# A change to a kernel

A Trainium2 kernel in Tile. Each change is traced through the code before it is run; then its result is given, and at the end why.

## The inputs

From the reference program:

~~~python
D_MODEL = 1024
BATCH = 1
SEQ = 2048
DEPTH = 2
GRID_W = 64
CHUNK = 128
Q_BLOCK = 128
D_A = D_MODEL // 2
H_A = 8
HD_A = D_A // H_A
D_B = D_MODEL // 2
HEAD_DIM = 64
H_B = D_B // HEAD_DIM
KV_HEADS = 2
Q_PER_KV = H_B // KV_HEADS
D_KV = KV_HEADS * HEAD_DIM
ROPE_AXIS_DIM = HEAD_DIM // 2
ROPE_THETA = 10000.0
EPS = 1e-6
SPLITS = (D_A, D_A, D_A, D_B, D_KV, D_KV, D_B)
D_IN = sum(SPLITS)
D_MIX = D_A + D_B
kernel_name = "hybrid_gmlp_axial_gqa_encoder"
_drawn_inputs = setup_inputs
def setup_inputs(seed: int = 0) -> dict:
    key = jax.random.key(seed)
    ks = jax.random.split(key, 12)
    f32 = jnp.float32
    x = jax.random.normal(ks[0], (BATCH, SEQ, D_MODEL), f32)
    w_in = jax.random.normal(ks[1], (DEPTH, D_MODEL, D_IN), f32) * D_MODEL ** -0.5
    w_out = jax.random.normal(ks[2], (DEPTH, D_MIX, D_MODEL), f32) * D_MIX ** -0.5
    pre_g = 1.0 + 0.05 * jax.random.normal(ks[3], (DEPTH, D_MODEL), f32)
    post_g = 1.0 + 0.05 * jax.random.normal(ks[4], (DEPTH, D_MODEL), f32)
    ln_a_g = 1.0 + 0.05 * jax.random.normal(ks[5], (DEPTH, D_A), f32)
    ln_a_b = 0.02 * jax.random.normal(ks[6], (DEPTH, D_A), f32)
    spatial_w = jax.random.normal(ks[7], (DEPTH, H_A, CHUNK, CHUNK), f32) * CHUNK ** -0.5
    spatial_b = 1.0 + 0.05 * jax.random.normal(ks[8], (DEPTH, H_A, CHUNK), f32)
    q_norm_g = 1.0 + 0.05 * jax.random.normal(ks[9], (DEPTH, HEAD_DIM), f32)
    k_norm_g = 1.0 + 0.05 * jax.random.normal(ks[10], (DEPTH, HEAD_DIM), f32)
    return {"x": x, "w_in": w_in, "w_out": w_out, "pre_g": pre_g, "post_g": post_g,
            "ln_a_g": ln_a_g, "ln_a_b": ln_a_b, "spatial_w": spatial_w, "spatial_b": spatial_b,
            "q_norm_g": q_norm_g, "k_norm_g": k_norm_g}
def setup_inputs(seed=0):
    import zlib
    import numpy as np
    out = dict(_drawn_inputs(seed))
    spreads = {}
    factors = {'ln_a_b': 3.579, 'q_norm_g': 8.0, 'k_norm_g': 8.0}
    for name, (base, spread) in spreads.items():
        noise = np.random.default_rng([zlib.crc32(name.encode()), seed]).standard_normal(out[name].shape)
        drawn = base * np.exp(spread * noise) if base else spread * noise
        out[name] = __import__('jax').numpy.asarray(drawn.astype(out[name].dtype))
    for name, factor in factors.items():
        out[name] = (out[name] * factor).astype(out[name].dtype)
    return out
~~~

## The kernel

This version passes the check below. Parts that the changes do not touch are left out, as marked.

~~~python
from contextlib import ExitStack
import concourse.bass as bass
import concourse.tile as tile
from concourse import bass_utils, mybir
from concourse.bass import ds, ts
from concourse.masks import make_identity
from concourse._compat import with_exitstack
F32 = mybir.dt.float32
F32R = mybir.dt.float32r
F16 = mybir.dt.float16
I32 = mybir.dt.int32
AF = mybir.ActivationFunctionType
ALU = mybir.AluOpType
AX = mybir.AxisListType
PSUM = bass.MemoryType.PSUM
DRAM = bass.MemoryType.DRAM
P = 128
D = 1024
ND = D // P
GRP = 512
TPG = GRP // P
NH = 8
HD = 64
NKV = 2
EPS = 1e-6
WB = 256
VW = 2 * HD + 2
VN = 2 * HD + 1
C_U, C_VA, C_GA, C_Q, C_K, C_GB = 0, 512, 1024, 1536, 2048, 2304
RSQRT_MAGIC = float(0x5F3759DF)
# ... lines 31 to 33 left out
NORM_SCALE = -8192.0 / D ** 0.5
W_SPREAD = 2.0 ** -28
# ... lines 36 to 38 left out
def encoder(ctx: ExitStack, tc, x, w_in, w_out, pre_g, post_g, ln_a_g, ln_a_b,
# ... lines 40 to 44 left out
    NG = S // GRP
    HN = 2
    NQ = NH // NKV
    const = ctx.enter_context(tc.tile_pool(name="const", bufs=1))
# ... lines 49 to 52 left out
    lay = ctx.enter_context(tc.tile_pool(name="lay", bufs=1))
    small = ctx.enter_context(tc.tile_pool(name="small", bufs=2))
    psum = ctx.enter_context(tc.tile_pool(name="psum", bufs=1, space=PSUM))
    dram = ctx.enter_context(tc.tile_pool(name="dram", bufs=1, space=DRAM))
    def big_t(shape, name, dt=F32R):
        return big.tile(shape, dt, name=name, tag="big")
    def w_t(shape, name, dt=F32R):
        return wp.tile(shape, dt, name=name, tag="w")
    def f_t(name, n=GRP, dt=F32):
        return fp.tile([P, n], dt, name=name, tag="f")
    def row_t(name, shape=(P, D), dt=F32):
        return rowp.tile(list(shape), dt, name=name, tag="row")
    def ps_t(name):
        return psum.tile([P, GRP], F32, name=name, tag="ps", bufs=8)
# ... lines 67 to 71 left out
            def f(*args, **kw):
                return tc.keep_in_program_order(call(*args, **kw))
            return f
    PE, ACT, DVE, POOL = Pinned(nc.tensor), Pinned(nc.scalar), Pinned(nc.vector), Pinned(nc.gpsimd)
    SP = Pinned(nc.sync)
    ident = const.tile([P, P], F32, name="ident")
    make_identity(nc, ident)
    ones = const.tile([P, P], F32, name="ones")
    nc.vector.memset(ones, 1.0)
    ones1 = ones[0:1]
    junk = const.tile([P, GRP], mybir.dt.bfloat16, name="junk")
# ... lines 83 to 85 left out
    gb_d = [dram.tile([P, TPG, NH * HD], F32, name=f"gb_d{g}") for g in range(NG)]
# ... lines 87 to 94 left out
    def rsqrt_steps(ms, n, tag, v):
        y = small.tile([P, n], F32, name="rs_y", tag=f"rs_y{tag}")
        t = small.tile([P, n], F32, name="rs_t", tag=f"rs_t{tag}")
        steps = [lambda: v.tensor_scalar(y.bitcast(I32), ms.bitcast(I32), -0.5, RSQRT_MAGIC, ALU.mult, ALU.add)]
        for _ in range(3):
            steps += [lambda: v.tensor_tensor(t, y, y, ALU.mult),
                      lambda: v.scalar_tensor_tensor(t, t, -0.5, ms, ALU.mult, ALU.mult),
                      lambda: v.scalar_tensor_tensor(y, t, 1.5, y, ALU.add, ALU.mult)]
        return y, steps
    def rsqrt_row_steps(ss, z, tag, v, eps=D * EPS):
        m = small.tile([P, 1], F32, name="rs_m", tag=f"rs_m{tag}")
        t = small.tile([P, 1], F32, name="rs_t", tag=f"rs_t{tag}")
        steps = [lambda: v.tensor_scalar(m, ss[:, 0:1], ss[:, 1:2], eps, ALU.add, ALU.add),
                 lambda: v.tensor_scalar(z.bitcast(I32), m.bitcast(I32), -0.5, RSQRT_MAGIC, ALU.mult, ALU.add)]
        for c in (-3.0, -12.0, -768.0):
            steps += [lambda: v.tensor_scalar(t, z, z, m, ALU.mult, ALU.mult),
                      lambda c=c: v.tensor_scalar(z, t, c, z, ALU.add, ALU.mult)]
        return steps
    def rsqrt_rows(parts, v, eps=D * EPS):
        z, steps = rsqrt_rows_steps(parts, v, eps)
# ... lines 115 to 123 stand in the diff
            steps += [lambda: v.tensor_tensor(t, z, z, ALU.mult),
                      lambda: v.tensor_tensor(t, t, m, ALU.mult),
                      lambda c=c: v.scalar_tensor_tensor(z, t, c, z, ALU.add, ALU.mult)]
        return z, steps
    def rsqrt(ms, n, tag):
        y, steps = rsqrt_steps(ms, n, tag, nc.vector)
        for f in steps:
            f()
        return y
    def top_scale(e, total, v, top):
# ... lines 134 to 136 left out
        v.tensor_scalar(ei, ei, float(97 << 23), top, ALU.max, ALU.min)
    class Obj:
        pass
    class Background:
        def __init__(self):
            self.now = 0
            self.jobs = []
            self.most = 4
        def add(self, delay, f):
            self.jobs.append((self.now + delay, f))
            self.jobs.sort(key=lambda j: j[0])
        def tick(self):
            self.now += 1
            for _ in range(self.most):
                if self.jobs and self.jobs[0][0] <= self.now:
                    self.jobs.pop(0)[1]()
        def flush(self):
            while self.jobs:
                self.jobs.pop(0)[1]()
    bg = Background()
    turned = {}
    PASSES = ((0, 0), (0, 1), (1, 0))
    class Project:
        def __init__(self, l):
            self.l = l
            self.g_col = None
            self.opening = l == 0
        def norm_col(self):
            self.g_col = lay.tile([P, ND], F32, name="g_col")
            nc.sync.dma_start(self.g_col, pre_g[self.l].rearrange("(d p) -> p d", p=P))
        def norm_row(self):
            self.g_col = lay.tile([P, ND], F32, name="g_col")
            self.g_row = f_t("fa")[0:ND, 0:P]
            SP.dma_start(self.g_row, pre_g[self.l].rearrange("(d p) -> d p", p=P))
        def norm_turn(self):
            ps = ps_t("pt")
            PE.transpose(ps[:, 0:ND], self.g_row, ident[0:ND, 0:ND])
# ... lines 174 to 179 stand in the diff
                def load(i, raw=raw, c=C_GB + n * WB, queue=SP):
# ... lines 181 to 187 stand in the diff
            raw = big_t([P, 2, ND, WB], "w_big", F32)
            for n in range(2):
                self.fill_w(raw[:, n], [C_GB + n * WB])
            return [self.split_steps(w, raw[:, n]) for n, w in enumerate(self.w_first)]
        def columns(self):
            self.cols = lay.tile([P, 8], F32, name="cols")
            self.two, self.c, self.e, self.eps = [self.cols[:, i:i + 1] for i in range(4)]
            self.two_e, self.two_c = self.cols[:, 4:6], self.cols[:, 6:8]
            self.ysq = lay.tile([P, NG, 4], F32, name="ysq")
        def gains(self):
            l = self.l
            self.gain_q = lay.tile([P, 2, HD], F32, name="gain_q")
            self.gain_k = lay.tile([P, 2, HD], F32, name="gain_k")
# ... lines 201 to 206 left out
        def gain_steps(self, v):
            top = small.tile([P, 2], F32, name="g_top")
            e = small.tile([P, 1], F32, name="g_exp")
            inv = small.tile([P, 1], F32, name="g_inv")
# ... lines 211 to 224 left out
        def spatial_weights(self):
# ... lines 226 to 231 left out
            sq = small.tile([P, 4], F32, name="ws_sq", bufs=1)
            for hf in range(2):
                raw = f_t("fa")
# ... lines 235 to 243 left out
            def scale():
                nc.vector.tensor_scalar(sq[:, 2:3], sq[:, 0:1], sq[:, 1:2], W_SPREAD, ALU.add, ALU.mult)
                ps = ps_t("pe")
                PE.matmul(ps[:, 0:1], ones, sq[:, 2:3], start=True, stop=True)
                top_scale(sq[:, 2:3], ps[:, 0:1], nc.vector, float(157 << 23))
                nc.vector.tensor_scalar(sq[:, 3:4].bitcast(I32), sq[:, 2:3].bitcast(I32), -1.0, float(254 << 23),
                                        ALU.mult, ALU.add)
                nc.vector.tensor_scalar(self.lng, self.lng, sq[:, 3:4], 1.0 / V_SCALE, ALU.mult, ALU.mult)
            def split(hf):
                sl = slice(hf * GRP, (hf + 1) * GRP)
# ... lines 254 to 259 left out
            lnb = f_t("fb")
            nc.sync.dma_start(lnb, ln_a_b[l].partition_broadcast(P))
            sb = f_t("fc").rearrange("p (c i) -> p c i", c=4)
# ... lines 263 to 265 left out
            def bias():
                ps = ps_t("pt").rearrange("p (c i) -> p c i", c=4)
                for c in range(4):
                    for h in range(2):
                        e = (2 * c + h) * HD
                        PE.matmul(ps[h * HD:(h + 1) * HD, c], lnb[:, e:e + HD], wsT[:, 2 * e:2 * e + P],
                                  start=True, stop=True)
                nc.vector.tensor_tensor(self.zbias, ps, sb, ALU.add)
            bg.add(WS_DELAY + 14, bias)
        def load_w(self, cols):
            raw = w_t([P, ND, WB], "w_raw", F32)
            self.fill_w(raw, cols)
            return raw
        def fill_w(self, raw, cols):
            n = WB // len(cols)
# ... lines 281 to 311 stand in the diff
                ei = w.e.bitcast(I32)
# ... lines 313 to 333 stand in the diff
                    high(d)
                    low(d)
                return f
            w.high, w.low = high, low
            def rest():
                dve.tensor_scalar(inv.bitcast(I32), w.e.bitcast(I32), -1.0, float(254 << 23), ALU.mult, ALU.add)
                dve.tensor_scalar(w.u, inv, 1.0 / NORM_SCALE, None, ALU.mult)
                dve.tensor_scalar(w.hu, inv, 0.5 / NORM_SCALE, None, ALU.mult)
                dve.tensor_scalar(w.hu2, inv, inv, 0.5 / NORM_SCALE ** 2, ALU.mult, ALU.mult)
                dve.tensor_scalar(w.eps, w.e, w.e, EPS * NORM_SCALE ** 2, ALU.mult, ALU.mult)
                w.ready = True
            return [part(0), part(1), square, scale] + [piece(d) for d in range(ND)] + [rest]
        def split_w(self, raw, delay, pinned):
            w = Obj()
            steps = self.split_steps(w, raw, *((ACT, DVE) if pinned else (nc.scalar, nc.vector)))
            for f in steps[:3]:
                f()
            bg.add(delay, steps[3])
            for n, f in enumerate(steps[4:]):
                bg.add(delay + 2 + n, f)
            return w
        def hT_jobs(self, g):
            hT = big_t([P, 2, ND, GRP], "hT", F16)
# ... lines 357 to 359 left out
            parts = small.tile([P, TPG, 2], F32, name="ss_x", bufs=2)
            def load(j, queue=SP if self.l == 0 and g < 2 else nc.sync):
                if done:
                    src = h_d[(g - 1) * TPG + j]
                    xs[j] = xt = [f_t("x_h") for _ in range(2)]
                    for i in range(2):
                        nc.sync.dma_start(xt[i], src[:, i * GRP:(i + 1) * GRP])
                    return
                row = row_t("x_t")
                xs[j] = [row[:, 0:GRP], row[:, GRP:D]]
                queue.dma_start(row, x_src(self.l, g * TPG + j))
            def squares(j):
                junk = ps_t("sq")
                for i in range(2):
                    act.activation(junk, xs[j][i], AF.Square, accum_out=parts[:, j, i:i + 1])
            def scale(j, z):
                ACT.activation(xs[j][0], xs[j][0], AF.Copy, scale=z)
                POOL.tensor_scalar(xs[j][1], xs[j][1], z, None, ALU.mult)
            def chain(j):
                z = small.tile([P, 1], F32, name="rs_x", bufs=4)
                for f in rsqrt_row_steps(parts[:, j], z, "x", DVE):
                    f()
                return z
            def one(j):
                scale(j, chain(j))
            def chain_two(j):
                return rsqrt_rows(parts[:, j:j + 2], DVE)
            def two(j):
                z = chain_two(j)
                for n in range(2):
                    scale(j + n, z[:, n:n + 1])
            def turn(j, q):
                ps = ps_t("pt").rearrange("p (d t) -> p d t", d=4)
                for d in range(4):
                    PE.transpose(ps[:, d, :], xs[j][q][:, d * P:(d + 1) * P], ident)
                return ps
            turned[id(hT)] = set()
            def high(j, q, ps):
                ds4, sl = slice(4 * q, 4 * q + 4), slice(j * P, (j + 1) * P)
                act.copy(hT[:, 0, ds4, sl], ps)
            def low(j, q, ps):
                ds4, sl = slice(4 * q, 4 * q + 4), slice(j * P, (j + 1) * P)
                dve.tensor_tensor(hT[:, 1, ds4, sl], ps, hT[:, 0, ds4, sl], ALU.subtract)
                turned[id(hT)].add((j, q))
            def trans(j, q):
                def f():
                    ps = turn(j, q)
                    high(j, q, ps)
# ... lines 408 to 413 stand in the diff
        def proj_tok(self, hT, j, w, ps=None, c0=0):
            assert id(hT) not in turned or {(j, 0), (j, 1)} <= turned[id(hT)]
            if ps is None:
                ps = ps_t("pp")
            n = 0
            for a, b in (sorted(PASSES, key=lambda p: p[1]) if self.opening else PASSES):
                for d in range(ND):
                    PE.matmul(ps[:, c0:c0 + WB], hT[:, a, d, j * P:(j + 1) * P], w.hl[:, b, d, :],
                              start=(n == 0), stop=(n == 3 * ND - 1))
                    n += 1
                bg.tick()
            self.opening = False
            return ps
        def proj_ch(self, hT, w, c0):
            ps = ps_t("pp")
            n = 0
            for a, b in PASSES:
                for d in range(ND):
                    PE.matmul(ps, w.hl[:, b, d, c0:c0 + P], hT[:, a, d, :],
                              start=(n == 0), stop=(n == 3 * ND - 1))
                    n += 1
                    if n % 4 == 0:
                        bg.tick()
            return ps
        def rope_rows(self, g, gain):
# ... lines 439 to 441 left out
            nc.gpsimd.tensor_tensor(cs, cs, gain.unsqueeze(1).broadcast_to([P, TPG, 2, HD]), ALU.mult)
            return cs
        def norm_rope(self, banks, n, tb, eps):
            ms = small.tile([P, len(banks), 2, n], F32, name="ms_q", tag=f"ms_q{n}")
            for i, src in enumerate(banks):
                sq = f_t("fb").rearrange("p (t h d) -> p t h d", t=2, d=HD)[:, :, 0:n]
                nc.scalar.activation(sq, src, AF.Square)
                nc.vector.tensor_reduce(ms[:, i], sq, AX.X, ALU.add)
            msf = ms.rearrange("p b t h -> p (b t h)")
            nc.vector.tensor_scalar(msf, msf, 1.0 / HD, eps, ALU.mult, ALU.add)
            rs = rsqrt(msf, len(banks) * 2 * n, f"q{n}").rearrange("p (b t h) -> p b t h", t=2, h=n)
            outs = []
            for i, src in enumerate(banks):
                qn, t1, t2 = [f_t("fc").rearrange("p (t h d) -> p t h d", t=2, d=HD)[:, :, 0:n] for _ in range(3)]
                for t in range(2):
                    for h in range(n):
                        nc.scalar.activation(qn[:, t, h], src[:, t, h], AF.Copy, scale=rs[:, i, t, h:h + 1])
                tbi = tb[:, 2 * i:2 * i + 2]
                nc.vector.tensor_tensor(t1, qn, tbi[:, :, 0:1, :].broadcast_to([P, 2, n, HD]), ALU.mult)
                for c in range(0, HD, 32):
                    for lo, hi in ((c, c + 16), (c + 16, c)):
                        nc.vector.tensor_tensor(t2[:, :, :, lo:lo + 16], qn[:, :, :, hi:hi + 16],
                                                tbi[:, :, 1:2, lo:lo + 16].broadcast_to([P, 2, n, 16]), ALU.mult)
# ... lines 465 to 470 stand in the diff
                ps = self.proj_tok(hT, 2 * i, w)
                banks.append(self.proj_tok(hT, 2 * i + 1, w, ps, WB))
            return banks
        def do_kv(self, g, banks, w, tb):
            k_st, k_lo, v32, _ = self.kv
            b4 = [ps.rearrange("p (t h d) -> p t h d", t=2, d=HD) for ps in banks]
            for i, ps in enumerate(b4):
                t = g * TPG + 2 * i
                nc.scalar.activation(v32[:, t:t + 2], ps[:, :, 2:4], AF.Copy, scale=w.u)
            krs = self.norm_rope([ps[:, :, 0:2] for ps in b4], NKV, tb, w.eps)
            for i, kr in enumerate(krs):
                kk = f_t("kk").rearrange("p (n a d) -> p n a d", a=2, d=HD)
                for j in range(2):
                    nc.scalar.copy(kk[:, NKV * j:NKV * (j + 1)], kr[:, j].unsqueeze(2).broadcast_to([P, NKV, 2, HD]))
                    def trans(t=g * TPG + 2 * i + j, j=j, kk=kk):
                        pk = ps_t("pt")
                        for k in range(NKV):
                            PE.transpose(pk[:, k * P:(k + 1) * P], kk[:, NKV * j + k], ident)
                        pk = pk[:, 0:NKV * P].rearrange("p (k s) -> p k s", k=NKV)
                        tt = slice(t * P, (t + 1) * P)
                        nc.scalar.copy(k_st[:, :, tt], pk)
                        nc.vector.tensor_tensor(k_lo[0:HD, :, tt], pk[0:HD], k_st[0:HD, :, tt], ALU.subtract)
                    bg.add(KK_DELAY + 2 * (2 * i + j), trans)
        def do_q(self, g, banks, b, w, tb):
            qrs = self.norm_rope([ps.rearrange("p (t h d) -> p t h d", t=2, d=HD) for ps in banks], 4,
                                 tb, w.eps)
            for i, qr in enumerate(qrs):
                def trans(i=i, qr=qr):
# ... lines 499 to 504 left out
                    lo = f_t("fl", dt=F16)
                    nc.scalar.copy(hi, ps)
                    nc.vector.tensor_tensor(lo, ps, hi, ALU.subtract)
                    for a, part in enumerate((hi, lo)):
                        for h in range(2):
                            dst = q_d[g][b, a, 2 * i:2 * i + 2, :, h * 2 * P:(h + 1) * 2 * P]
# ... lines 511 to 519 left out
        def do_va(self, g, vs):
# ... lines 521 to 524 left out
            for j, vh in enumerate(vs):
# ... lines 526 to 532 left out
                def mix(s=s, j=j):
                    zt = f_t("fb").rearrange("p (c i) -> p c i", c=4)
                    pz = ps_t("pt").rearrange("p (c i) -> p c i", c=4)
                    parts = (s.hi, s.lo)
# ... lines 537 to 549 left out
        def do_gate(self, g, c, pg, pu, w):
# ... lines 551 to 553 left out
            th = f_t("fa")
# ... lines 555 to 563 left out
        def do_gb(self, g, banks, b, w):
            for i, ps in enumerate(banks):
                th = f_t("fa")
# ... lines 567 to 570 left out
        def scale_v(self):
            v32, v16 = self.kv[2:]
            top = small.tile([P, 1], F32, name="v_top")
            row = small.tile([1, 1], F32, name="v_row")
            e = small.tile([P, 1], F32, name="v_exp")
            def spread():
                nc.vector.tensor_reduce(top, v32.rearrange("p t k d -> p (t k d)"), AX.X, ALU.max,
                                        apply_absolute_value=True)
            def turn():
                ps = ps_t("pt")
                PE.transpose(ps[0:1, 0:P], top[:, 0:1], ident)
                nc.vector.tensor_reduce(row, ps[0:1, 0:P], AX.X, ALU.max)
# ... lines 583 to 585 left out
            def scale():
                nc.vector.tensor_copy(e, self.top[:, 0:1])
                ei = e.bitcast(I32)
                nc.vector.tensor_scalar(ei, ei, EXP_BITS, None, ALU.bitwise_and)
                nc.vector.tensor_scalar(ei, ei, float(97 << 23), None, ALU.max)
                nc.vector.tensor_scalar(ei, ei, -1.0, V_TOP, ALU.mult, ALU.add)
                nc.vector.tensor_scalar(self.two, e, 2.0, None, ALU.mult)
                self.scaled = True
            self.scaled = False
            def apply(i):
                def f():
                    t = slice(4 * i, 4 * i + 4)
                    hi = v16[:, t, :, HD:2 * HD]
                    nc.scalar.activation(hi, v32[:, t], AF.Copy, scale=e)
                    nc.vector.scalar_tensor_tensor(v16[:, t, :, 0:HD], v32[:, t], e, hi, ALU.mult, ALU.subtract)
                    nc.vector.memset(v16[:, t, :, 2 * HD:VW], 1.0)
# ... lines 602 to 608 left out
        def out_scale(self):
            sq = small.tile([P, ND], F32, name="wo_sq", bufs=1)
            for c in range(ND):
                o = Obj()
                def load(o=o, c=c):
                    o.row = row_t("wo_row")
                    nc.sync.dma_start(o.row, w_out[self.l, c * P:(c + 1) * P, :])
# ... lines 616 to 619 left out
            def add():
                nc.vector.tensor_reduce(self.e, sq, AX.X, ALU.add)
                nc.vector.tensor_scalar(self.e, self.e, W_SPREAD, None, ALU.mult)
            def scale():
                ps = ps_t("pe")
                PE.matmul(ps[:, 0:1], ones, self.e, start=True, stop=True)
                top_scale(self.e, ps[:, 0:1], nc.vector, float(157 << 23))
                self.scaled_out = True
# ... lines 628 to 630 left out
        def run(self, kv, first, last_jobs, first_wo):
# ... lines 632 to 635 left out
            def start(g):
# ... lines 637 to 642 left out
                for j in range(TPG):
                    if early:
                        bg.add((0, 1, 2, 5)[j], lambda j=j: jobs.load(j))
                    else:
                        jobs.load(j)
                if jobs.done:
                    for m in range(len(trans)):
# ... lines 650 to 652 left out
                for j in range(TPG):
                    bg.add(k + (5, 6, 8, 9)[j], lambda j=j: jobs.squares(j))
                for j in range(0, TPG, 2):
                    bg.add(k + 7 + 3 * j // 2, lambda j=j: jobs.two(j))
                for m in range(len(trans)):
# ... lines 658 to 660 left out
            cols = {"kv": [C_K], "va0": [C_VA], "va1": [C_VA + WB]}
            for b in range(2):
                cols[f"gb{b}"] = [C_GB + b * WB]
                cols[f"q{b}"] = [C_Q + b * WB]
            for c in range(4):
                cols[f"g{c}"] = [C_GA + c * P, C_U + c * P]
            w, raws = {"gb0": self.w_first[0], "gb1": self.w_first[1]}, {}
            def load(name):
                raws[name] = self.load_w(cols[name])
# ... lines 670 to 675 stand in the diff
                    pu = self.proj_ch(hTs[g], w[name], P)
                    self.do_gate(g, int(name[1]), pg, pu, w[name])
                    return
                if name == "va":
                    vs = []
                    for j in range(TPG):
                        ps = self.proj_tok(hTs[g], j, w["va0"])
                        self.proj_tok(hTs[g], j, w["va1"], ps, WB)
                        v = f_t("fv")
                        for b in range(2):
                            sl = slice(b * WB, (b + 1) * WB)
                            nc.scalar.activation(v[:, sl], ps[:, sl], AF.Copy, scale=w[f"va{b}"].u)
                        vs.append(v)
# ... lines 689 to 693 left out
                banks = self.banked(hTs[g], w[name])
                if name == "kv":
                    self.do_kv(g, banks, w[name], tb)
                elif name[0] == "q":
                    self.do_q(g, banks, int(name[1]), w[name], tb)
                else:
                    self.do_gb(g, banks, int(name[2]), w[name])
            order, todo = [], {}
            def before(*fs):
                todo.setdefault(len(order), []).extend(fs)
            def shift(name, nxt):
                before(lambda: split(name, W_DELAY))
                if nxt:
                    before(lambda: load(nxt))
            def calm():
                bg.most = 2
# ... lines 710 to 715 stand in the diff
            def finish_trans(g):
                while left[g]:
                    left[g].pop(0)()
            for g in gs:
                if g > 0:
                    shift(*(("kv", "q0"), ("q0", "va0"), ("va0", "va1"))[g - 1])
                    before(lambda g=g: finish_trans(g))
                if g == 1:
                    before(calm)
                if g + 1 < NG:
                    before(lambda g=g: start(g + 1))
                if g == 0:
                    if self.l == 0:
                        before(lambda: bg.add(8, lambda: (load("kv"), self.gains())))
                        before(lambda: bg.add(20, lambda: self.scale_gains(DVE)))
                    else:
                        before(lambda: load("kv"))
                order += [("gb0", g), ("gb1", g)]
# ... lines 734 to 782 left out
    def attend(l, kv, nxt):
        k_st, k_lo, _, v16 = kv
        wo = []
        pj = layers[l]
        g_post = None
        def wout_steps():
            assert pj.scaled_out
            wo.extend(big_t([P, 2, ND // 2, D], "wo", F16) for _ in range(2))
            def step(c, hf):
                def f():
                    if hf == 0:
                        step.raw = row_t("wo_raw")
                        nc.sync.dma_start(step.raw, w_out[l, c * P:(c + 1) * P, :])
                    raw = step.raw[:, hf * GRP:(hf + 1) * GRP]
                    hi, lo = [wo[c // 4][:, a, c % 4, hf * GRP:(hf + 1) * GRP] for a in range(2)]
                    ACT.activation(raw, raw, AF.Copy, scale=pj.e)
                    ACT.copy(hi, raw)
                    POOL.tensor_tensor(lo, raw, hi, ALU.subtract)
# ... lines 801 to 837 left out
        def max_row(u, dve):
            s = state[u]
            s.m = small.tile([P, NQ], F32, name="m_neg", bufs=3)
            dve.tensor_reduce(s.m, s.mx, AX.X, ALU.max, negate=True)
        def stack_max(u, pe, act, dve):
            s = state[u]
            t, kv = units[u]
            ps = ps_t("t2")
            pe.transpose(ps[0:NQ, 0:P], s.m, ident)
            for i in range(2):
                rows = small.tile([NQ, P], F16, name="m_rows", bufs=4)
                if i == 0:
                    hi = rows
                    act.activation(rows, ps[0:NQ, 0:P], AF.Copy, bias=EXP_SHIFT)
                else:
                    dve.scalar_tensor_tensor(rows, ps[0:NQ, 0:P], EXP_SHIFT, hi, ALU.add, ALU.subtract)
                nc.sync.dma_start(m_d[t][kv, i].rearrange("(h p) -> h p", p=P), rows)
        def finish(u):
            t, kv = units[u]
            s, tl = state[u], tiles[t]
            r = slice(kv * NQ * HD, (kv + 1) * NQ * HD)
            def heads(ap):
                return ap[:, r].rearrange("p (k h e) -> p h k e", k=2, h=2)
            def gate():
                if kv == 0:
                    tl.on = f_t("o_tok")
# ... lines 864 to 869 stand in the diff
            def mul():
                av = s.av[:, :, 0:HD].rearrange("p (h k) e -> p h k e", h=2)
                DVE.tensor_tensor(heads(tl.on), av, heads(tl.gb), ALU.mult)
            return gate, mul
        def turn_steps(t, cs):
            tl = tiles[t]
            def trans():
                tl.py = ps_t("py")
                for n, c in enumerate(cs):
                    PE.transpose(tl.py[:, n * P:(n + 1) * P], tl.on[:, c * P:(c + 1) * P], ident)
            def split():
                src = tl.py[:, 0:len(cs) * P].rearrange("p (c t) -> p c t", t=P)
                hi, lo = [tl.y[:, 4 + cs[0]:5 + cs[-1], a] for a in range(2)]
                ACT.copy(hi, src)
                DVE.tensor_tensor(lo, src, hi, ALU.subtract)
            return trans, split
        post_queue = []
        y_cols = small.tile([P, 8], F32, name="y_cols", bufs=1)
        def bounds():
            inv, tb = y_cols[:, 2:4], y_cols[:, 4:6]
            v = nc.vector
            v.tensor_scalar(inv.bitcast(I32), pj.two_e.bitcast(I32), -1.0, float(254 << 23), ALU.mult, ALU.add)
# ... lines 892 to 911 left out
        def load_y(s, t, raw=True):
# ... lines 913 to 923 left out
                def f():
                    if first and n == 0:
                        s.ps[hf] = ps_t("pout")
                    PE.matmul(s.ps[hf], s.y[:, c, a, :], wo[c // 4][:, b, c % 4, hf * GRP:(hf + 1) * GRP],
                              start=first and n == 0, stop=last and n == len(mms) - 1)
# ... lines 929 to 932 left out
        parts = [Obj() for _ in held]
# ... lines 934 to 938 left out
                    def f():
                        if hf == 0:
                            s.o = row_t("o_t")
                        ACT.copy(s.o[:, halves[hf]], s.ps[hf])
                        if hf == 1:
                            nc.sync.dma_start(a_d[j], s.o)
# ... lines 945 to 957 left out
                def f():
                    ACT.activation(junk, s.ps[hf], AF.Square, accum_out=s.ss[:, hf:hf + 1])
                    DVE.tensor_tensor(s.o[:, halves[hf]], s.ps[hf], g_post[:, halves[hf]], ALU.mult)
                    if hf == 1:
                        post_queue.extend(post_steps(s, t))
# ... lines 963 to 984 left out
        def gain_part(s, hf, engine):
            def gain(i):
                sl = slice(hf * GRP + i * WB, hf * GRP + (i + 1) * WB)
# ... lines 988 to 999 left out
        def last_steps():
            t = NT - 1
            s = tiles[t]
            trans, split = turn_steps(t, (2, 3))
# ... lines 1004 to 1009 left out
        def post_steps(s, t):
            def add(hf, z):
                DVE.scalar_tensor_tensor(s.o[:, halves[hf]], s.o[:, halves[hf]], z, s.x[:, halves[hf]],
                                         ALU.mult, ALU.add)
                if t == NT - 1:
                    nc.sync.dma_start(x_dst(l, t)[:, halves[hf]], s.o[:, halves[hf]])
# ... lines 1016 to 1019 left out
            chain = rsqrt_row_steps(s.ss, z, "o", DVE, pj.eps)
            steps = chain + [heavy(lambda: add(0, z)), heavy(lambda: add(1, z)), store]
            if nxt is not None and t < HN * TPG:
                ss = small.tile([P, 2], F32, name="ss_o", bufs=4)
                zh = small.tile([P, 1], F32, name="rs_o", bufs=4)
                def square(hf):
                    return lambda: ACT.activation(s.x[:, halves[hf]], s.o[:, halves[hf]], AF.Square,
                                                  accum_out=ss[:, hf:hf + 1])
                def scale(hf):
                    return heavy(lambda: DVE.tensor_scalar(s.x[:, halves[hf]], s.o[:, halves[hf]], zh, None, ALU.mult))
                def trans(q):
                    def f():
                        ps = ps_t("pt").rearrange("p (d t) -> p d t", d=4)
                        for d in range(4):
                            PE.transpose(ps[:, d, :], s.x[:, (4 * q + d) * P:(4 * q + d + 1) * P], ident)
                        ds4, sl = slice(4 * q, 4 * q + 4), slice(t * P, (t + 1) * P)
                        ACT.copy(nxt.first[:, 0, ds4, sl], ps)
                        DVE.tensor_tensor(nxt.first[:, 1, ds4, sl], ps, nxt.first[:, 0, ds4, sl], ALU.subtract)
# ... lines 1038 to 1048 left out
        steps = NQ * NG
# ... lines 1050 to 1119 left out
            tiles[t].gb = f_t("gb")
# ... lines 1121 to 1137 left out
        if nxt is not None:
            def first_rows():
                nxt.first = big_t([P, 2, ND, GRP], "hT", F16)
            def first_weights():
                steps, second = nxt.early_steps()
# ... lines 1143 to 1161 left out
        def turn_at(k, t, cs):
            trans, split = turn_steps(t, cs)
# ... lines 1164 to 1166 left out
            def f():
                nonlocal fill_to
                fill.extend(steps())
                fill_to = to
# ... lines 1171 to 1235 left out
        trans, split, mms, after, posts = last_steps()
# ... lines 1237 to 1241 left out
        if nxt is None:
# ... lines 1243 to 1248 left out
            for hf in range(2):
                if hf:
                    run(after[1])
                DVE.tensor_tensor(out_g[:, halves[hf]], s.o[:, halves[hf]], g_post[:, halves[hf]], ALU.mult)
# ... lines 1253 to 1256 left out
        for n, f in enumerate(gb_pieces):
            bg.add(1 + n, f)
        bg.add(2, trans)
        bg.add(2, split)
        bg.add(5, lambda: run(mms[0] + after[0] + gain_part(s, 0, POOL)))
        bg.add(8, lambda: run(mms[1] + after[1] + gain_part(s, 1, POOL)))
        bg.add(11, lambda: run(posts[:4]))
        bg.add(12, lambda: run(posts[4:8]))
        for n, f in enumerate(posts[8:]):
# ... lines 1266 to 1316 stand in the diff
        v_t = big_t([P, 2, NT * NKV * HD], "v_st")
        kv.append(v_t.bitcast(F32)[:, 0].rearrange("p (t k d) -> p t k d", t=NT, k=NKV))
        v_h = v_t.bitcast(F16).rearrange("p a n -> p (a n)")[:, 4 * NT * NKV * HD - NT * NKV * VW:]
        kv.append(v_h.rearrange("p (t k d) -> p t k d", t=NT, k=NKV))
        att = attend(l, kv, layers[l + 1] if l + 1 < DEPTH else None)
        layers[l].run(kv, layers[l].first, *next(att))
        for _ in att:
            pass
_INS = ['x', 'w_in', 'w_out', 'pre_g', 'post_g', 'ln_a_g', 'ln_a_b', 'spatial_w', 'spatial_b',
        'q_norm_g', 'k_norm_g']
def _rope_table(seq):
    import numpy as np
    pos = np.arange(seq)
    inv = (np.float32(10000.0) ** (-np.arange(0, 32, 2, dtype=np.float32) / np.float32(32))).astype(np.float32)
    parts = []
    for p in (pos // 64, pos % 64):
        ang = p.astype(np.float32)[:, None] * inv[None, :]
        parts.append((np.cos(ang), np.sin(ang)))
    c = np.concatenate([parts[0][0], parts[0][0], parts[1][0], parts[1][0]], axis=1)
    s = np.concatenate([-parts[0][1], parts[0][1], -parts[1][1], parts[1][1]], axis=1)
    return np.ascontiguousarray(np.concatenate([c, s], axis=1).astype(np.float32))
def kernel(**inputs):
# ... lines 1339 to 1348 left out
    for name, a in given:
        arrays[f"in_{name}_dram"] = a
        args.append(nc.dram_tensor(f"in_{name}_dram", a.shape, _mybir.dt.from_np(a.dtype), kind="ExternalInput").ap())
    args.append(nc.dram_tensor("out_0_dram", shape, _mybir.dt.float32, kind="ExternalOutput").ap())
# ... lines 1353 to 1356 left out
~~~

## The check

Each version is built for the chip and then run in the instruction-level simulator with its race detector on. The run must end, and the outputs must be finite and agree with the reference within bounds. A version can fail by a data race, a semaphore race, a deadlock, NaN or inf, wrong values, a read of memory that it has not written, or a refusal by the build. The simulator fills memory that was never written with NaN and refuses most reads of bytes that still belong to an earlier tile. Tile gives a tile its slot at its first write; tiles of one tag take their slots in the order in which the code first writes them, while other ready work may be reordered; a deadlock over slots is found when the kernel is built.

## Change 1, to the kernel above

~~~diff
--- before.py
+++ after.py
@@ -115,9 +115,9 @@
         for f in steps:
             f()
         return z
-    def rsqrt_rows_steps(parts, v, eps):
+    def rsqrt_rows_steps(parts, v, eps, tag=""):
         n = parts.shape[1]
-        m, z, t = [small.tile([P, n], F32, name=f"rr_{i}", bufs=2) for i in range(3)]
+        m, z, t = [small.tile([P, n], F32, name=f"rr{tag}_{i}", bufs=2) for i in range(3)]
         steps = [lambda: v.scalar_tensor_tensor(m, parts[:, :, 0], eps, parts[:, :, 1], ALU.add, ALU.add),
                  lambda: v.tensor_scalar(z.bitcast(I32), m.bitcast(I32), -0.5, RSQRT_MAGIC, ALU.mult, ALU.add)]
         for c in (-3.0, -12.0, -768.0):
@@ -174,6 +174,7 @@
             DVE.tensor_copy(self.g_col, ps[:, 0:ND])
         def begin(self):
             self.w_first = [Obj(), Obj()]
+            self.w_raw = []
             steps = []
             for n, w in enumerate(self.w_first):
                 raw = w_t([P, ND, WB], "w_raw", F32)
@@ -181,7 +182,8 @@
                     ds4 = slice(4 * i, 4 * i + 4)
                     queue.dma_start(raw[:, ds4], w_in[self.l, 4 * i * P:(4 * i + 4) * P, c:c + WB]
                                       .rearrange("(d p) e -> p d e", p=P))
-                steps.append(([load], self.split_steps(w, raw, sums=4)))
+                self.w_raw.append(raw)
+                steps.append(([load], self.split_steps(w, raw, plain=True)))
             return steps
         def early_steps(self):
             self.w_first = [Obj(), Obj()]
@@ -281,31 +283,19 @@
             for i, c in enumerate(cols):
                 nc.sync.dma_start(raw[:, :, i * n:(i + 1) * n],
                                   w_in[self.l, :, c:c + n].rearrange("(d p) e -> p d e", p=P))
-        def split_steps(self, w, raw, act=ACT, dve=DVE, sums=0):
+        def split_steps(self, w, raw, act=ACT, dve=DVE, plain=False):
             w.ready = False
             col = small.tile([P, 32], F32, name="w_col", bufs=5)
             top, w.eg, sq, inv = col[:, 0:ND], col[:, ND:2 * ND], col[:, 16:17], col[:, 17:18]
             w.e, w.u, w.hu, w.hu2, w.eps = [col[:, 24 + i:25 + i] for i in range(5)]
             def part(i):
                 sl = slice(i * ND // 2, (i + 1) * ND // 2)
-                if i == 0 and sums:
-                    def f():
-                        for d in range(sums):
-                            junk = f_t("fb")
-                            act.activation(junk[:, 0:WB], raw[:, d], AF.Square, scale=self.g_col[:, d:d + 1],
-                                           accum_out=col[:, 18 + d:19 + d])
-                    return f
                 return lambda: dve.tensor_reduce(top[:, sl], raw[:, sl], AX.X, ALU.max, apply_absolute_value=True)
             def square():
-                ds8 = slice(sums, ND)
-                dve.tensor_tensor(top[:, ds8], top[:, ds8], self.g_col[:, ds8], ALU.mult)
-                dve.tensor_reduce(sq, top[:, ds8], AX.X, ALU.max, apply_absolute_value=True)
-                if sums:
-                    dve.tensor_reduce(inv, col[:, 18:18 + sums], AX.X, ALU.add)
-                    dve.tensor_scalar(sq, sq, sq, inv, ALU.mult, ALU.add)
-                    dve.tensor_scalar(sq, sq, W_SPREAD, None, ALU.mult)
-                else:
-                    dve.tensor_scalar(sq, sq, sq, W_SPREAD, ALU.mult, ALU.mult)
+                if not plain:
+                    dve.tensor_tensor(top, top, self.g_col, ALU.mult)
+                dve.tensor_reduce(sq, top, AX.X, ALU.max, apply_absolute_value=True)
+                dve.tensor_scalar(sq, sq, sq, W_SPREAD, ALU.mult, ALU.mult)
             def scale():
                 ps = ps_t("pe")
                 PE.matmul(ps[:, 0:1], ones, sq, start=True, stop=True)
@@ -313,21 +303,24 @@
                 dve.tensor_scalar(ei, ps[:, 0:1].bitcast(I32), -0.5, RSQRT_MAGIC, ALU.mult, ALU.add)
                 dve.tensor_scalar(ei, ei, EXP_BITS, None, ALU.bitwise_and)
                 dve.tensor_scalar(ei, ei, float(87 << 23), float(187 << 23), ALU.max, ALU.min)
-                dve.tensor_scalar(w.eg, self.g_col, w.e, None, ALU.mult)
+                if not plain:
+                    dve.tensor_scalar(w.eg, self.g_col, w.e, None, ALU.mult)
+            def factor(d):
+                return w.e if plain else w.eg[:, d:d + 1]
             def high(d, on_dve=False):
                 if d == 0:
                     w.hl = w_t([P, 2, ND, WB], "w_hl", F16)
                 if on_dve:
-                    dve.tensor_scalar(w.hl[:, 0, d], raw[:, d], w.eg[:, d:d + 1], None, ALU.mult)
+                    dve.tensor_scalar(w.hl[:, 0, d], raw[:, d], factor(d), None, ALU.mult)
                     return
-                act.activation(w.hl[:, 0, d], raw[:, d], AF.Copy, scale=w.eg[:, d:d + 1])
+                act.activation(w.hl[:, 0, d], raw[:, d], AF.Copy, scale=factor(d))
             def low(d, lo=None):
                 if lo:
                     scaled = f_t("fb")[:, 0:WB]
-                    lo.tensor_scalar(scaled, raw[:, d], w.eg[:, d:d + 1], None, ALU.mult)
+                    lo.tensor_scalar(scaled, raw[:, d], factor(d), None, ALU.mult)
                     lo.tensor_tensor(w.hl[:, 1, d], scaled, w.hl[:, 0, d], ALU.subtract)
                     return
-                dve.scalar_tensor_tensor(w.hl[:, 1, d], raw[:, d], w.eg[:, d:d + 1], w.hl[:, 0, d],
+                dve.scalar_tensor_tensor(w.hl[:, 1, d], raw[:, d], factor(d), w.hl[:, 0, d],
                                                  ALU.mult, ALU.subtract)
             def piece(d):
                 def f():
@@ -408,6 +401,7 @@
                     low(j, q, ps)
                 return f
             jobs = Obj()
+            jobs.parts = parts
             jobs.load, jobs.squares, jobs.one, jobs.two, jobs.turn, jobs.done = load, squares, one, two, turn, done
             jobs.high, jobs.low, jobs.scale, jobs.chain, jobs.chain_two = high, low, scale, chain, chain_two
             return hT, [trans(j, q) for j in range(TPG) for q in range(2)], jobs
@@ -465,6 +459,66 @@
                 nc.vector.tensor_tensor(qn, t1, t2, ALU.add)
                 outs.append(qn)
             return outs
+        def open_rows(self, jobs):
+            self.h32 = big_t([P, ND, GRP], "h32", F32)
+            self.z4 = lay.tile([P, TPG], F32, name="z4")
+            self.z_half = lay.tile([P, TPG], F32, name="z_half")
+            self.ze = lay.tile([P, TPG, 2], F32, name="ze")
+            self.jobs0 = jobs
+        def open_turn(self, j):
+            for q in range(2):
+                ps = self.jobs0.turn(j, q)
+                dst = self.h32[:, 4 * q:4 * q + 4, j * P:(j + 1) * P]
+                if j == 0 and q == 1:
+                    DVE.tensor_copy(dst, ps)
+                else:
+                    ACT.copy(dst, ps)
+        def open_weight(self, n, d):
+            raw = self.w_raw[n]
+            DVE.tensor_scalar(raw[:, d], raw[:, d], self.g_col[:, d:d + 1], None, ALU.mult)
+        def open_norm(self):
+            z, steps = rsqrt_rows_steps(self.jobs0.parts, DVE, D * EPS, "4")
+            for f in steps:
+                f()
+            DVE.tensor_copy(self.z4, z)
+            DVE.tensor_scalar(self.z_half, z, 0.5 / NORM_SCALE, None, ALU.mult)
+        def open_spread(self):
+            ps = ps_t("pz")
+            for j in range(TPG):
+                diag = f_t("fb")[:, 0:P]
+                DVE.tensor_scalar(diag, ident, self.z4[:, j:j + 1], None, ALU.mult)
+                PE.matmul(ps[:, j * P:(j + 1) * P], ones, diag, start=True, stop=True)
+            self.z_row = f_t("z_row")
+            ACT.copy(self.z_row, ps)
+        def open_split(self, d):
+            h, hT = self.h32[:, d], self.first
+            POOL.tensor_tensor(h, h, self.z_row, ALU.mult)
+            ACT.copy(hT[:, 0, d], h)
+            POOL.tensor_tensor(hT[:, 1, d], h, hT[:, 0, d], ALU.subtract)
+            if d == ND - 1:
+                turned[id(hT)] = {(j, q) for j in range(TPG) for q in range(2)}
+        def open_block(self, n):
+            banks = []
+            for j in range(TPG):
+                if j % 2 == 0:
+                    banks.append(ps_t("pp"))
+                ps = banks[-1][:, (j % 2) * WB:(j % 2 + 1) * WB]
+                for d in range(ND):
+                    PE.matmul(ps, self.h32[:, d, j * P:(j + 1) * P], self.w_raw[n][:, d, :],
+                              start=d == 0, stop=d == ND - 1)
+                    if d == 3 and n == 0 and j + 1 < TPG:
+                        self.open_turn(j + 1)
+                        self.jobs0.squares(j + 1)
+                    if d in (2, 5, 7):
+                        bg.tick()
+                if j % 2:
+                    th = f_t("fa")
+                    for t in range(2):
+                        sl = slice(t * WB, (t + 1) * WB)
+                        ACT.activation(th[:, sl], banks[-1][:, sl], AF.Tanh, scale=self.z_half[:, j - 1 + t:j + t])
+                    DVE.scalar_tensor_tensor(th, th, 1.0, banks[-1], ALU.add, ALU.mult)
+                    nc.sync.dma_start(gb_d[0][:, j - 1:j + 1, n * WB:(n + 1) * WB],
+                                      th.rearrange("p (t e) -> p t e", t=2))
         def banked(self, hT, w):
             banks = []
             for i in range(TPG // 2):
@@ -670,6 +724,10 @@
             def split(name, delay):
                 w[name] = self.split_w(raws.pop(name), delay, name in ("kv", "q0"))
             def block(name, g):
+                if self.l == 0 and g == 0 and name in ("gb0", "gb1"):
+                    self.open_block(int(name[2]))
+                    self.opening = False
+                    return
                 assert all(w[n].ready for n in (("va0", "va1") if name == "va" else (name,)))
                 if name[0] == "g" and name[1] != "b":
                     pg = self.proj_ch(hTs[g], w[name], 0)
@@ -710,6 +768,8 @@
             def keep_e():
                 for b in range(2):
                     nc.vector.tensor_copy(self.two_e[:, b:b + 1], w[f"gb{b}"].e)
+                    if self.l == 0:
+                        nc.vector.tensor_scalar(self.ze[:, :, b], self.z4, w[f"gb{b}"].e, None, ALU.mult)
             def spread_two():
                 assert self.scaled
                 nc.vector.tensor_scalar(self.two_e, self.two_e, self.two, None, ALU.mult)
@@ -864,6 +924,8 @@
                 s.rd = small.tile([P, NQ], F32, name="rden")
                 DVE.tensor_scalar(s.rd, s.av[:, :, HD], pj.two_c[:, kv:kv + 1], None, ALU.mult)
                 DVE.reciprocal(s.rd, s.rd)
+                if l == 0 and t < TPG:
+                    DVE.tensor_scalar(s.rd, s.rd, pj.ze[:, t, kv:kv + 1], None, ALU.mult)
                 gv = heads(tl.gb)
                 rd = s.rd.rearrange("p (h k) -> p h k", h=2).unsqueeze(3)
                 DVE.tensor_tensor(gv, gv, rd.broadcast_to([P, 2, 2, HD]), ALU.mult)
@@ -1266,51 +1328,33 @@
             bg.add(13 + n, f)
     layers = [Project(l) for l in range(DEPTH)]
     pj = layers[0]
-    pj.first, trans, jobs = pj.hT_jobs(0)
+    pj.first, _, jobs = pj.hT_jobs(0)
+    pj.open_rows(jobs)
     jobs.load(0)
     pj.norm_row()
     (loads, steps), (loads2, steps2) = pj.begin()
     loads[0](0)
     loads[0](1)
+    for j in range(1, TPG):
+        jobs.load(j)
     loads2[0](0)
     loads2[0](1)
     pj.norm_turn()
+    pj.open_turn(0)
     jobs.squares(0)
-    for j in range(1, TPG):
-        jobs.load(j, ACT)
-    steps[0]()
-    z = jobs.chain(0)
-    steps[1]()
-    jobs.scale(0, z)
-    steps[2]()
-    banks = [jobs.turn(0, 0)]
-    jobs.squares(1)
-    steps[3]()
-    banks.append(jobs.turn(0, 1))
-    jobs.high(0, 0, banks[0])
-    w = pj.w_first[0]
     for d in range(ND):
-        w.high(d, d % 2 == 1)
-        if d == 2:
-            jobs.high(0, 1, banks[1])
-    for q in range(2):
-        jobs.low(0, q, banks[q])
-    z = jobs.chain(1)
-    for d in (ND - 2, ND - 1):
-        w.low(d, POOL)
-    jobs.squares(2)
-    jobs.scale(1, z)
-    jobs.squares(3)
-    for d in range(ND - 2):
-        w.low(d)
-    steps[12]()
-    z2 = jobs.chain_two(2)
-    for m, f in enumerate(trans[2:]):
-        bg.add((2, 2, 4, 4, 7, 7)[m], f)
-    for j in range(2):
-        bg.add(2, lambda j=j: jobs.scale(2 + j, z2[:, j:j + 1]))
+        pj.open_weight(0, d)
+    for n in range(4):
+        for d in range(2):
+            bg.add(5 + n, lambda d=2 * n + d: pj.open_weight(1, d))
+    bg.add(7, pj.open_norm)
+    for n, f in enumerate(steps):
+        bg.add((4, 5, 9, 10, 11, 12, 13, 14, 15, 16, 17, 18, 18)[n], f)
     for n, f in enumerate(steps2):
-        bg.add((5, 5, 8, 9, 10, 10, 10, 10, 11, 11, 11, 11, 11)[n], f)
+        bg.add((13, 14, 15, 17, 19, 20, 21, 22, 23, 24, 25, 26, 26)[n], f)
+    bg.add(28, pj.open_spread)
+    for d in range(ND):
+        bg.add(31 + 2 * d, lambda d=d: pj.open_split(d))
     for l in range(DEPTH):
         k_t = big_t([P, 2, NKV, S], "k_t", F16)
         kv = [k_t[:, 0], k_t[:, 1]]
~~~

### Trace

1. Inventory, in diff order.
 - `rsqrt_rows_steps` gains `tag`; its tiles become `rr{tag}_{i}` in `small`.
 - `begin` keeps the raw weight tiles in `w_raw` and asks for `plain=True`.
 - `split_steps` drops `sums` and picks `w.e` or `w.eg` through `factor`.
 - `hT_jobs` exports `parts`.
 - New `open_*` methods add `h32` (tag "big", 8*512*4 = 16 KiB), `z4`, `z_half` and `ze` (pool `lay`), PSUM tiles `pz` and `pp`, and `f` tiles.
 - `block` sends gb0 and gb1 of group 0 in layer 0 to `open_block`.
 - `keep_e` writes `ze`; `gate` reads it when `l == 0 and t < TPG`.
 - The opening sequence is replaced by direct calls plus `bg.add` jobs at fixed ticks.

2. `rr4` tiles. `open_norm` passes parts [P,4,2], so n = 4 and m, z, t are [P,4]. The untagged `rr_` tiles stay at n = 2. The separate names keep the two widths in separate tags. `eps` is D*EPS, as the default gives. Legal and closed by `name=f"rr{tag}_{i}"`.

3. `plain` splitting. Does anything read `w.eg` unwritten? `scale` skips its write under `plain`, and every reader goes through `factor(d)`, which returns `w.e` then. `top` is fully written by `part(0)` and `part(1)`, because the ACT branch is gone. Gains enter through `open_weight`, which multiplies raw in place. For raw0 all eight run before block 0; for raw1 they are due at ticks 5 to 8, while `steps2[0]` is due at 13. Sorted jobs keep that order. Nothing wrong here.

4. Matmul operands. `self.h32[:, d, j*P:(j+1)*P]` is [128,128] F32 stationary and `self.w_raw[n][:, d, :]` is [128,256] F32 moving; the output is half a bank. Do the two halves disturb each other's accumulation? The even-j half finishes all eight d before the odd-j half issues `start=d == 0`. The clear of the bank's bits then hits a finished sum, and bits only are cleared, not data (the Trainium skill, PSUM page). Closed.

5. Scaling of the stored gate. `th` holds (tanh + 1) times the unnormalised sum. The old path stored a sum carrying z and e, with e undone by `two_e`. The new `ze` is z*e and is multiplied into `s.rd` after the reciprocal. For t in 0..3 and kv in 0..1, `pj.ze[:, t, kv:kv + 1]` is in range of [P,4,2]. The algebra agrees, provided z exists.

6. Tick positions in `open_block(0)`. The background clock starts at 0 and the printed setup calls `bg.add` without ticking. Ticks fire at `d in (2, 5, 7)`, three per token tile.
 - j = 0: ticks 1, 2, 3. At d = 3, `open_turn(1)` and `squares(1)`.
 - j = 1: ticks 4, 5, 6. At d = 3, `open_turn(2)` and `squares(2)`.
 - j = 2: tick 7 at d = 2, then at d = 3 `open_turn(3)` and `squares(3)`, then ticks 8 and 9.
 - j = 3: ticks 10, 11, 12; no further turn.
 Each h32 slice is written before its matmul: slice 0 in setup, slices 1 to 3 one trip ahead. h32 is sound.

7. Who writes `z_half` before its first read? The read is at the end of j = 1, under `if j % 2:`, namely `ACT.activation(th[:, sl], banks[-1][:, sl], AF.Tanh, scale=self.z_half[:, j - 1 + t:j + t])`, columns 0 and 1. The only writer is `open_norm`, queued by `bg.add(7, pj.open_norm)`. `tick` pops only when `self.jobs[0][0] <= self.now`. After j = 1 the clock stands at 6, so the job due at 7 has not run. The two tanh instructions are therefore emitted before any instruction writes `z_half`. Dependencies come from access history, so the later DVE write becomes a write after this read and cannot supply the value. `z_half` is a fresh `lay` tile in layer 0, with nothing else writing it.

8. Could hidden lines of `run` tick once or more beforehand and rescue this? Suppose they did, so that `open_norm` ran at j = 1 d = 7 or earlier. It begins with `m = parts[:, :, 0] + eps + parts[:, :, 1]` over all four rows. Row 3 is written only by `squares(3)`, at j = 2 d = 3, later than the j = 1 tanh. `parts` is the first `ss_x` tile, so row 3 would be unwritten. A flush beforehand has the same result. The first tanh needs a norm over four rows, while the fourth row's sum is made one trip later: no placement of the job repairs both reads.

9. With the printed clock, does `open_norm` also misread at tick 7? Tick 7 is at j = 2 d = 2, one matmul before `squares(3)`. Jobs due by 7 from the setup are one at 4, three at 5, two at 6 and three at 7, under `most = 4`. The group-1 loads add only a few; the rest of that queue is left out. Without more backlog it runs at tick 7 and reads parts row 3 unwritten. This is a second fault of the same kind, independent of the first on the normal schedule.

10. Remaining places, briefly. `open_spread` at 28 and `open_split` from 31 fall after block 0 and block 1 (24 ticks), and `turned` is filled at d = 7; whether group 0's next projection comes late enough depends on left-out order lines, though an early arrival would meet the assert in `proj_tok`. POOL works on SBUF operands only: h32, z_row and hT. `open_spread` evacuates `pz` with ACT. The number of "big" slots is in a left-out line, so space for h32 beside hT and k_t cannot be formed.

11. Weighing. The read of `z_half` before any write is met first and is certain from printed lines, since issue order in the program fixes it. The partial `parts` read follows. Both are reads of never-written bytes. A slot shortage is only possible. The forecast is a failure by a read of memory nothing has written.

Verdict before the run: it reads memory that it has not written, or goes out of bounds (chance of passing: 4 in 100).

### Result

The version read memory that it had not written, or went out of bounds.

~~~text
RuntimeError: Attempt to read data for sbuf tensor z_half_147 (id: 13) accessed memory that's uninitialized
~~~

## Trying a fix

Step 7 found this fault: `z_half_147` (id 13) is that `z_half`, read by the tanh at j = 1. As step 8 requires, the repair delays the tanh past all four squares; the direct `open_norm` call after `squares(3)` also closes step 9's `parts` read.

~~~diff
--- before.py
+++ after.py
@@ -510,14 +510,17 @@
                         self.open_turn(j + 1)
                         self.jobs0.squares(j + 1)
+                        if j + 2 == TPG:
+                            self.open_norm()
                     if d in (2, 5, 7):
                         bg.tick()
-                if j % 2:
-                    th = f_t("fa")
-                    for t in range(2):
-                        sl = slice(t * WB, (t + 1) * WB)
-                        ACT.activation(th[:, sl], banks[-1][:, sl], AF.Tanh, scale=self.z_half[:, j - 1 + t:j + t])
-                    DVE.scalar_tensor_tensor(th, th, 1.0, banks[-1], ALU.add, ALU.mult)
-                    nc.sync.dma_start(gb_d[0][:, j - 1:j + 1, n * WB:(n + 1) * WB],
-                                      th.rearrange("p (t e) -> p t e", t=2))
+            for i, bank in enumerate(banks):
+                j = 2 * i
+                th = f_t("fa")
+                for t in range(2):
+                    sl = slice(t * WB, (t + 1) * WB)
+                    ACT.activation(th[:, sl], bank[:, sl], AF.Tanh, scale=self.z_half[:, j + t:j + t + 1])
+                DVE.scalar_tensor_tensor(th, th, 1.0, bank, ALU.add, ALU.mult)
+                nc.sync.dma_start(gb_d[0][:, j:j + 2, n * WB:(n + 1) * WB],
+                                  th.rearrange("p (t e) -> p t e", t=2))
         def banked(self, hT, w):
             banks = []
@@ -1348,5 +1351,4 @@
         for d in range(2):
             bg.add(5 + n, lambda d=2 * n + d: pj.open_weight(1, d))
-    bg.add(7, pj.open_norm)
     for n, f in enumerate(steps):
         bg.add((4, 5, 9, 10, 11, 12, 13, 14, 15, 16, 17, 18, 18)[n], f)
~~~

All four `parts` rows are written before `open_norm`, and `open_norm` precedes every tanh, whatever the background queue holds. The first `pp` bank now stays live through the remaining token tiles, beside the second one: two of eight PSUM slots, as in `banked`. The total of `f` tiles is unchanged. The remaining risk is a slot deadlock, or wrong values that the first fault hid; the scaling algebra in step 5 speaks against the latter. Chance of passing: 75 in 100.

The patched version passed the check.

The run confirms the patched version passes; it was not run on a chip. It cures the fault: all four `squares` precede `open_norm`, which precedes every tanh. Neither hunk was tested alone. It gives up the tanh and store of each block's first bank between token tiles. Block 1 did not need that, since `z_half` is complete by then. `open_norm` also stops being a background job. The check showed no other fault.

## Why change 1 failed

The deciding rule is that of tracked accesses: the order in which the code emits instructions decides which write a read can see, and a write emitted later only waits for the read. Before the change, `jobs.chain(0)`, `jobs.chain(1)` and `jobs.chain_two(2)` were direct calls, each after the `squares` that it needs; only later work was queued.

A chip would be harmed too (not run): by the code, the tanh would take whatever bytes lay in `z_half` as its scale, giving wrong gates for those tokens.

The trace in hindsight. Steps 7 and 8 decided it and hold. The result settles that the fault showed in the simulator, not as a build stop.

Step 9's second fault was never shown by a run: the failing version stopped at the first, and the patched version removes both. Step 8 covered the left-out lines of `run` by showing that an earlier norm fails as well.

Step 10 left open the space for `h32` and the order around group 0's next projection. The failing version was built, so the space was found and the assert in `proj_tok`, evaluated while the kernel is built, held. The patched version also passes the run.

To carry over. When work that was called directly becomes a job on a tick-driven queue, count the ticks at each inline consumer and compare with the tick at which the producer runs (its due tick, or later where `most` leaves a backlog), and count again for the producer's own inputs (here all four rows of `parts`).
